# A change to a kernel

A Trainium2 kernel in Tile. Each change is traced through the code before it is run; then its result is given, and at the end why.

## The inputs

From the reference program:

~~~python
D_MODEL = 1024
BATCH = 1
SEQ = 1024
DEPTH = 1
N_META = 16
BLOCK = 128
WINDOW = 128
HEAD_DIM = 64
A_HEADS = D_MODEL // 256
A_V_DIM = 2 * HEAD_DIM
A_WIDTH = A_HEADS * A_V_DIM
B_HEADS = D_MODEL // 128
B_KV_HEADS = max(1, B_HEADS // 4)
B_GROUP = B_HEADS // B_KV_HEADS
B_WIDTH = B_HEADS * HEAD_DIM
D_FF = -(-8 * D_MODEL // (3 * 256)) * 256
EPS = 1e-6
QA_W = A_HEADS * 2 * HEAD_DIM
KA_W = A_HEADS * 2 * HEAD_DIM
VA_W = A_WIDTH
QB_W = B_WIDTH
KB_W = B_KV_HEADS * HEAD_DIM
VB_W = B_KV_HEADS * HEAD_DIM
GATE_W = D_MODEL
PROJ_W = QA_W + KA_W + VA_W + QB_W + KB_W + VB_W + 2 * GATE_W
kernel_name = "hybrid_diffattn_swa_gated_encoder"
_drawn_inputs = setup_inputs
def setup_inputs(seed: int = 0) -> dict:
    key = jax.random.key(seed)
    ks = jax.random.split(key, 20)
    def w(k, shape, fan_in):
        return jax.random.normal(k, shape, jnp.float32) * (fan_in ** -0.5)
    def gain(k, shape):
        return 1.0 + 0.02 * jax.random.normal(k, shape, jnp.float32)
    return {
        "x": jax.random.normal(ks[0], (BATCH, SEQ, D_MODEL), jnp.float32),
        "meta_tokens": jax.random.normal(ks[1], (N_META, D_MODEL), jnp.float32),
        "norm_mix": gain(ks[2], (DEPTH, D_MODEL)),
        "w_in": w(ks[3], (DEPTH, D_MODEL, PROJ_W), D_MODEL),
        "lambda_q1": 0.1 * jax.random.normal(ks[4], (DEPTH, HEAD_DIM), jnp.float32),
        "lambda_k1": 0.1 * jax.random.normal(ks[5], (DEPTH, HEAD_DIM), jnp.float32),
        "lambda_q2": 0.1 * jax.random.normal(ks[6], (DEPTH, HEAD_DIM), jnp.float32),
        "lambda_k2": 0.1 * jax.random.normal(ks[7], (DEPTH, HEAD_DIM), jnp.float32),
        "subln_gain": gain(ks[8], (DEPTH, A_V_DIM)),
        "sink_logits": 0.5 * jax.random.normal(ks[9], (DEPTH, B_HEADS), jnp.float32),
        "w_branch_a": w(ks[10], (DEPTH, A_WIDTH, D_MODEL), A_WIDTH),
        "w_branch_b": w(ks[11], (DEPTH, B_WIDTH, D_MODEL), B_WIDTH),
        "w_out": w(ks[12], (DEPTH, D_MODEL, D_MODEL), D_MODEL),
        "norm_ffn": gain(ks[13], (DEPTH, D_MODEL)),
        "w_ff_gate": w(ks[14], (DEPTH, D_MODEL, D_FF), D_MODEL),
        "w_ff_up": w(ks[15], (DEPTH, D_MODEL, D_FF), D_MODEL),
        "w_ff_down": w(ks[16], (DEPTH, D_FF, D_MODEL), D_FF),
        "norm_final": gain(ks[17], (D_MODEL,)),
    }
def setup_inputs(seed=0):
    import zlib
    import numpy as np
    out = dict(_drawn_inputs(seed))
    spreads = {}
    factors = {'norm_mix': 3.231,
     'lambda_k1': 3.904,
     'lambda_q2': 4.143,
     'subln_gain': 6.242,
     'sink_logits': 64.0,
     'norm_ffn': 3.974,
     'norm_final': 8.264}
    for name, (base, spread) in spreads.items():
        noise = np.random.default_rng([zlib.crc32(name.encode()), seed]).standard_normal(out[name].shape)
        drawn = base * np.exp(spread * noise) if base else spread * noise
        out[name] = __import__('jax').numpy.asarray(drawn.astype(out[name].dtype))
    for name, factor in factors.items():
        out[name] = (out[name] * factor).astype(out[name].dtype)
    return out
~~~

## The kernel

This version passes the check below. Parts that the changes do not touch are left out, as marked.

~~~python
from contextlib import ExitStack
from itertools import chain
import concourse.bass as bass
import concourse.tile as tile
from concourse import mybir
from concourse.masks import make_identity
from concourse._compat import with_exitstack
F32 = mybir.dt.float32
F32R = mybir.dt.float32r
I32 = mybir.dt.int32
AF = mybir.ActivationFunctionType
ALU = mybir.AluOpType
AX = mybir.AxisListType
PSUM = bass.MemoryType.PSUM
DRAM = bass.MemoryType.DRAM
P = 128
S = 1024
D = 1024
NM = 16
L = S + NM
DC = D // P
NT = S // P
HD = 64
AH = 4
BH = 8
BG = 2
FF = 2816
NF = FF // P
EPS = 1e-6
LAMBDA_INIT = 0.2
FAR = 1e32
SC = 5
N_WAIT = 3
PP2 = 2
COMBINE_POOL = (0, 1, 2, 3)
SLOTS = "sgsgsngsgsgstntnt"
S_BUFS = (2, 2)
AT_BUFS = 2
G_BUFS = 2
HOLD = 36
GT_BUFS = 4
WB_BUFS = 3
RAW_BUFS = 2
G_HEAD = 6
G_FIRST = 18
QK_BUFS = 3
W_BUFS = 2
X_BUFS = 2
T_LAG = 1
# ... lines 50 to 56 stand in the diff
def encoder_block(ctx: ExitStack, tc: tile.TileContext, x, meta, norm_mix, w_in, lq1, lk1, lq2, lk2,
                  subln, sink, w_ba, w_bb, w_o, norm_ffn, w_g, w_u, w_d, norm_final, out, dbg=None):
    nc = tc.nc
    x = x[0]
    out = out[0]
    w_in, w_ba, w_bb, w_o = w_in[0], w_ba[0], w_bb[0], w_o[0]
    w_g, w_u, w_d = w_g[0], w_u[0], w_d[0]
    def f32(ap):
        return ap.bitcast(F32)
    def pool(name, side="left", space=None, bufs=1):
        kw = {} if space is None else {"space": space}
        if space is not DRAM:
            kw["reuse_waits"] = "tile"
        cm = tc.tile_pool(name=name, bufs=bufs, side=side, **kw)
        p = cm.__enter__()
        return p, lambda: cm.__exit__(None, None, None)
    const, close_const = pool("const")
    small, close_small = pool("small", bufs=4)
    dram, close_dram = pool("dram", space=DRAM)
    def bank(p, tag, name, bufs):
        return p.tile([P, 512], F32, tag=tag, name=name, bufs=bufs)
    qa_d = [dram.tile([2, P, S], F32, name=f"qa_d{h}") for h in range(AH)]
    ka_d = [dram.tile([2, P, L], F32, name=f"ka_d{h}") for h in range(AH)]
    va_d = [dram.tile([P, 2, 9, P], F32, name=f"va_d{h}") for h in range(AH)]
    g_d = [dram.tile([P, S], F32, name=f"g_d{i}") for i in range(16)]
    ya_d = [dram.tile([P, S], F32, name=f"ya_d{h}") for h in range(4)]
    yb_d = [dram.tile([P, S], F32, name=f"yb_d{h}") for h in range(4)]
    ident = const.tile([P, P], F32, name="ident")
    make_identity(nc, ident)
    ones = const.tile([P, 1], F32, name="ones")
    nc.gpsimd.memset(ones, 1.0)
    neg_half = const.tile([P, 4], F32, name="neg_half")
    nc.gpsimd.memset(neg_half, -0.5)
    def split(hi, lo, src, lo_eng):
        nc.scalar.activation(hi, src, AF.Copy)
        lo_eng.tensor_tensor(lo, src, f32(hi), ALU.subtract)
    def rstd_of(ss, n, parts, name):
        r = small.tile([P, 1], F32, tag="rstd", name=name)
        nc.gpsimd.tensor_scalar(r[:parts], ss, 1.0 / n, EPS, ALU.mult, ALU.add)
        nc.gpsimd.tensor_tensor(r[:parts], r[:parts], neg_half[:parts, 0:1], ALU.pow)
        return r
    def row(p, src, n, name):
        t = p.tile([P, n], F32, name=name, bufs=1)
        nc.sync.dma_start(t, src.broadcast_to([P, n]))
        return t
    def normed(p, src, parts, gain, name, tag="xn", bufs=2, on_pool=False):
        xn = p.tile([P, D], F32, tag=tag, name=f"xn_{name}", bufs=bufs)
        ss = small.tile([P, 1], F32, tag="ss", name=f"ss_{name}")
        nc.scalar.activation(xn[:parts], src, AF.Square, accum_out=ss[:parts])
        r = rstd_of(ss[:parts], D, parts, f"rstd_{name}")
        if on_pool:
            nc.gpsimd.tensor_scalar(xn[:parts], src, r[:parts], 1.0, ALU.mult, ALU.mult)
            nc.gpsimd.tensor_tensor(xn[:parts], xn[:parts], gain[:parts], ALU.mult)
        else:
            nc.vector.scalar_tensor_tensor(xn[:parts], src, r[:parts], gain[:parts], ALU.mult, ALU.mult)
        return xn
    def transposed(pp, xn, parts, hi, lo, at, name):
        for b in range(2):
            pt = pp(f"ptn_{name}_{b}").rearrange("p (c t) -> p c t", c=4)
            for c in range(4):
                k = 4 * b + c
                nc.tensor.transpose(pt[:, c, :parts], xn[:parts, k * P:(k + 1) * P], ident[:parts, :parts])
            h = hi[:, 4 * b:4 * b + 4, at:at + parts]
            nc.scalar.activation(h, pt[:, :, :parts], AF.Copy)
            nc.vector.tensor_tensor(lo[:, 4 * b:4 * b + 4, at:at + parts], pt[:, :, :parts], f32(h), ALU.subtract)
    acon, close_acon = pool("acon", "right")
    hpool, close_hpool = pool("hpool", "right")
    wpool, close_wpool = pool("wpool", "right")
    stage, close_stage = pool("stage", "right")
    psum2 = None
    psum1, close_psum1 = pool("psum1", space=PSUM)
    def pp_bank(name):
        return bank(psum1, "pp", name, 3 if psum1 is not psum2 else PP2)
    hT_hi = hpool.tile([P, DC, L], F32R, name="hT_hi")
    hT_lo = hpool.tile([P, DC, L], F32R, name="hT_lo")
# ... lines 132 to 137 left out
    def prep(col, name, p=None):
        w = wpool.tile([P, DC, P], F32, tag="w", name=f"w_{name}", bufs=2)
        nc.sync.dma_start(w, w_in[:, col:col + P].rearrange("(c p) n -> p c n", p=P))
        p, bufs = (p, 1) if p else (wpool, W_BUFS)
        wh = p.tile([P, DC, P], F32R, tag="wh", name=f"wh_{name}", bufs=bufs)
        wl = p.tile([P, DC, P], F32R, tag="wl", name=f"wl_{name}", bufs=bufs)
        split(wh, wl, w, nc.gpsimd)
        return wh, wl
# ... lines 146 to 152 left out
    def ensure(n):
        while order and len(prepped) < n:
            col = order.pop(0)
            prepped[col] = prep(col, f"c{col}")
    turning_v = []
    def project_steps(col, chunks, name, evac):
        wh, wl = prepped.pop(col)
        terms = [(wh, hT_hi), (wh, hT_lo), (wl, hT_hi)]
        for at, n in chunks:
            ps = pp_bank(f"pp_{name}_{at}")
            for c in range(DC):
                for i, (a, b) in enumerate(terms):
                    nc.tensor.matmul(ps[:, :n], a[:, c, :], b[:, c, at:at + n],
                                     start=(c == 0 and i == 0), stop=(c == DC - 1 and i == 2))
                if c == DC - 1:
                    evac(ps[:, :n], at, n)
                yield
    def project(col, chunks, name, evac):
        ensure(1)
        for i, _ in enumerate(project_steps(col, chunks, name, evac)):
            if i % DC == V_AT and turning_v:
                next(turning_v[0], None)
        ensure(W_BUFS - 1)
    def evac_split(scale, consume):
        def run(ps, at, n):
            st = stage.tile([P, 2, 512], F32R, tag="qk", name="qk_stage", bufs=QK_BUFS)
            hi, lo = st[:, 0, :n], st[:, 1, :n]
            if scale is None:
                nc.scalar.activation(hi, ps, AF.Copy)
                nc.vector.tensor_tensor(lo, ps, f32(hi), ALU.subtract)
            else:
                nc.scalar.activation(hi, ps, AF.Copy, scale=scale)
                nc.vector.scalar_tensor_tensor(lo, ps, scale, f32(hi), ALU.mult, ALU.subtract)
            consume(f32(st), at, n)
        return run
    def project_v(col, name, evac):
        vt = bpool.tile([P, L + NM], F32, tag="vt", name=f"vt_{name}", bufs=1)
        project(col, K_CHUNKS, name, lambda ps, at, n: nc.scalar.copy(vt[:, at:at + n], ps))
        nc.vector.tensor_copy(vt[:, L:L + NM], vt[:, S:L])
        def turn():
            for b in range(3):
                nb = 4 if b < 2 else 1
                kp = P if b < 2 else 2 * NM
                pt = pp_bank(f"pv_{name}_{b}").rearrange("p (c t) -> p c t", c=4)
                for i in range(nb):
                    k = 4 * b + i
                    nc.tensor.transpose(pt[:kp, i, :], vt[:, k * P:k * P + kp], ident)
                evac(pt[:kp, :nb, :], 4 * b, nb, kp)
                yield
        turning_v[:] = [turn()]
    def flush_v():
        for g in turning_v:
            for _ in g:
                pass
    bpool, close_bpool = pool("bpool")
    kb = [bpool.tile([P, 2, NT, 144], F32R, name=f"kb{g}") for g in range(BG)]
    vb = [bpool.tile([P, 9, P], F32R, name=f"vb{g}") for g in range(BG)]
    def kb_consume(st, at, n):
        b0, nb = at // P, n // P
        for g in range(BG):
            rows = slice(64 * g, 64 * g + 64)
            for hl in range(2):
                for var, dst in ((0, slice(64 * hl, 64 * hl + 64)), (1, slice(64 - 64 * hl, 128 - 64 * hl))):
                    nc.sync.dma_start(f32(kb[g])[dst, var, b0:b0 + nb, 0:P],
                                      st[rows, hl, :nb * P].rearrange("p (b k) -> p b k", k=P))
                    if n % P:
                        nc.sync.dma_start(f32(kb[g])[dst, var, :, P:144],
                                          st[rows, hl, nb * P:n].unsqueeze(1).broadcast_to([64, NT, NM]))
    def vb_evac(pt, k0, nb, kp):
        for g in range(BG):
            src = pt[:, :, 64 * g:64 * g + 64]
            hi = vb[g][:kp, k0:k0 + nb, 0:64]
            lo = vb[g][:kp, k0:k0 + nb, 64:128]
            nc.scalar.activation(hi, src, AF.Copy)
            nc.vector.tensor_tensor(lo, src, f32(hi), ALU.subtract)
    def new_qb(g):
        return bpool.tile([P, 4, S], F32R, tag="qb", name=f"qb{g}", bufs=1)
# ... lines 230 to 243 left out
    def attend_b(g, t, qb):
        nm = f"{g}_{t}"
        b0, b1 = max(t - 1, 0), min(t + 2, NT)
# ... lines 247 to 250 left out
        st = bpool.tile([P, 4, 432], F32, tag="bs", name=f"bs_{nm}", bufs=2)
# ... lines 252 to 255 left out
        for r in range(4):
            ps = bank(psum1, "bs", f"bps_{nm}_{r}", 2)
# ... lines 258 to 263 left out
        for r in range(4):
            nc.scalar.activation(st[:, r, :W], st[:, r, :W], AF.Exp, bias=mn[:, r:r + 1], scale=-1.0,
                                 accum_out=dn[:, r:r + 1])
# ... lines 267 to 275 left out
        def finish():
            py = bank(psum1, "by", f"bpy_{nm}", 1)
            blocks = [(k, P, (k - b0) * 144) for k in range(b0, b1)] + [(8, 2 * NM, (t - b0) * 144 + P)]
            for k, kp, o in blocks:
                pt = bank(psum1, "bt", f"bpt_{nm}_{k}", 2).rearrange("p (r t) -> p r t", r=4)
                for r in range(4):
                    nc.tensor.transpose(pt[:kp, r, :], st[:, r, o:o + P] if k < 8 else md[:, r], ident)
                tr = bpool.tile([P, 2, 4, P], F32R, tag="btr", name=f"btr_{nm}_{k}", bufs=4)
                nc.scalar.activation(tr[:kp, 0], pt[:kp], AF.Copy)
                lo = tr[:, 1] if k < 8 else tr[:NM, 0]
                nc.vector.tensor_tensor(lo, pt[:lo.shape[0]], f32(tr[:lo.shape[0], 0]), ALU.subtract)
                for hl in range(2 if k < 8 else 1):
                    nc.tensor.matmul(py, vb[g][:kp, k, :], tr[:kp, hl].rearrange("p r t -> p (r t)"),
                                     start=(k == b0 and hl == 0), stop=(k == 8))
            y1 = bpool.tile([64, 512], F32, tag="by1", name=f"by1_{nm}", bufs=2)
            nc.scalar.copy(y1, py[64:128])
            nc.vector.tensor_tensor(y1, py[0:64], y1, ALU.add)
            for jj in range(2):
                for par in range(2):
                    r = 2 * jj + par
                    nc.sync.dma_start(yb_d[2 * g + jj][64 * par:64 * par + 64, t * P:(t + 1) * P],
                                      y1[:, r * P:(r + 1) * P])
# ... lines 298 to 304 left out
    xts, xns, done, early = {}, {}, [], []
# ... lines 306 to 315 left out
        tag, bufs = ("vt", 1) if i % 3 == 2 else ("bs", 2)
        xns[t] = normed(bpool, xts.pop(t)[:parts], parts, gmix, f"a{t}", tag=tag, bufs=bufs)
# ... lines 318 to 376 left out
    for i in range(2):
        cols = slice(960 * i, 960 * i + 960)
# ... lines 379 to 414 left out
    def project_a(h):
# ... lines 416 to 423 left out
        def va_evac(pt, k0, nb, kp):
            vs = stage.tile([P, 2, 4, P], F32R, tag="qk", name="va_stage", bufs=QK_BUFS)
            hi, lo = vs[:kp, 0, :nb, :], vs[:kp, 1, :nb, :]
# ... lines 427 to 451 left out
    def branch_w(p, o, src, nme):
        w = p.tile([P, 4, P], F32, tag="w", name=f"wbr{nme}_{o}", bufs=2)
        nc.sync.dma_start(w, src[:, o * P:(o + 1) * P].rearrange("(c p) n -> p c n", p=P))
        wh = p.tile([P, 2, 4, P], F32R, tag="wh", name=f"wbh{nme}_{o}", bufs=WB_BUFS)
        split(wh[:, 0], wh[:, 1], w, nc.gpsimd)
        return wh
    def branch_mm(ps, w, src, tk):
        for j in range(4):
            for n, (a, b) in enumerate(((0, 0), (0, 1), (1, 0))):
                nc.tensor.matmul(ps, w[:, a, j, :], src[j][:, b, tk],
                                 start=(j == 0 and n == 0), stop=(j == 3 and n == 2))
    def gate_steps():
        for i in range(16):
            def g_evac(ps, at, n, i=i):
                st = gstage.tile([P, 512], F32, tag="g", name="gate_stage", bufs=G_BUFS)
                nc.scalar.copy(st, ps)
                nc.sync.dma_start(g_d[i][:, at:at + n], st)
            ensure(1)
            col = (C_GB if i < 8 else C_GA) + (i % 8) * P
            for _ in project_steps(col, Q_CHUNKS, f"g{i}", g_evac):
                yield
            ensure(W_BUFS - 1)
    close_stage()
    gstage, close_stage = pool("gstage", "right")
# ... lines 476 to 478 left out
    def load_a(h):
        p = apool
        qs, ks = [None, None], [None, None]
        for m in (1, 0):
            q = qs[m] = p.tile([P, S], F32R, tag=f"q{m}", name=f"aq{h}_{m}")
            k = ks[m] = p.tile([P, 2, L], F32R, tag=f"k{m}", name=f"ak{h}_{m}")
# ... lines 485 to 493 left out
    def scores_a(h, t, ld, s):
        slope = 2.0 ** -(2 * (h + 1))
        qs, ks, _ = ld
        nm = f"{h}_{t}"
        mn = small.tile([P, 2, 4], F32, tag="amn", name=f"amn_{nm}")
        dn = small.tile([P, 2], F32, tag="adn", name=f"adn_{nm}")
        u0 = 896 - t * P
        for m in (1, 0):
            s[m] = apool.tile([P, L + 2 * NM], F32, tag=f"s{m}", name=f"as{m}_{nm}", bufs=S_BUFS[m])
            low = far_a
            for i, (k0, n) in enumerate(A_CHUNKS):
                ps = bank(psum2, "sc", f"aps_{nm}_{m}_{k0}", SC)
                for vv in range(2):
                    nc.tensor.matmul(ps[:, :n], qs[m][:, t * P:(t + 1) * P], ks[m][:, vv, k0:k0 + n],
                                     start=(vv == 0), stop=(vv == 1))
                parts = [(k0, min(k0 + n, S), dist[:, u0 + k0:u0 + min(k0 + n, S)])]
                if k0 + n > S:
                    parts.insert(0, (S, L, no_dist))
                for j, (a, b, far_by) in enumerate(parts):
                    nc.vector.tensor_tensor_reduce(s[m][:, a:b], ps[:, a - k0:b - k0], far_by, slope, low,
                                                   ALU.add, ALU.min, mn[:, m, i + j:i + j + 1])
                    low = mn[:, m, i + j:i + j + 1]
                if i < 2:
                    yield
            nc.scalar.activation(s[m][:, 0:L], s[m][:, 0:L], AF.Exp, bias=low, scale=-1.0, accum_out=dn[:, m:m + 1])
            nc.vector.reciprocal(dn[:, m:m + 1], dn[:, m:m + 1])
            if m:
                (nc.gpsimd if t % 4 in COMBINE_POOL else nc.vector).tensor_scalar(
                    s[1][:, 0:L], s[1][:, 0:L], dn[:, 1:2], neglam, ALU.mult, ALU.mult)
            yield
        nc.vector.scalar_tensor_tensor(s[0][:, 0:L], s[0][:, 0:L], dn[:, 0:1], s[1][:, 0:L], ALU.mult, ALU.add)
        nc.gpsimd.tensor_copy(s[0][:, L:L + 2 * NM].rearrange("p (a k) -> p a k", a=2),
                              s[0][:, S:L].unsqueeze(1).broadcast_to([P, 2, NM]))
    def transpose_a(h, t, s, at_):
        i = t % 2
        for b in range(3):
            nb = 4 if b < 2 else 1
            kp = P if b < 2 else 3 * NM
            pt = bank(psum2, "sc", f"apt_{h}_{t}_{b}", SC).rearrange("p (k t) -> p k t", k=4)
            for j in range(nb):
                k = 4 * b + j
                nc.tensor.transpose(pt[:kp, j, :], s[:, k * P:k * P + kp], ident)
            hi = at_[:kp, 4 * b:4 * b + nb, 0, i * P:(i + 1) * P]
            lo = at_[:, 4 * b:4 * b + nb, 1, i * P:(i + 1) * P] if b < 2 else hi[:NM]
            nc.scalar.activation(hi, pt[:kp, :nb], AF.Copy)
            nc.vector.tensor_tensor(lo, pt[:lo.shape[0], :nb], f32(hi)[:lo.shape[0]], ALU.subtract)
            yield
    def values_a(h, t, v, at_, py):
        cols = slice(t % 4 // 2 * 256, t % 4 // 2 * 256 + 256)
        for part in range(3):
            for k in range(3 * part, 3 * part + 3):
                kp = P if k < 8 else 3 * NM
                for j, (a, b) in enumerate(((0, 0), (0, 1), (1, 0)) if k < 8 else ((0, 0),)):
                    nc.tensor.matmul(py[:, cols], v[:kp, a, k, :], at_[:kp, k, b, :],
                                     start=(k == 0 and j == 0), stop=(k == 8))
            yield
    def normed_a(h, c, py):
        nm = f"{h}_{c}"
        ysq = apool.tile([P, 512], F32, tag="ysq", name=f"ysq_{nm}", bufs=1)
        nc.scalar.activation(ysq, py, AF.Square)
        yg = apool.tile([P, 512], F32, tag="yg", name=f"yg_{nm}", bufs=2)
        nc.scalar.activation(yg, py, AF.Copy, scale=gsub)
        yield
        pst = bank(psum2, "sc", f"apst_{nm}", SC)
        for i in range(4):
            nc.tensor.matmul(pst[:, i:i + 1], ysq[:, i * P:(i + 1) * P], ones, start=True, stop=True)
        f = small.tile([P, 4], F32, tag="af", name=f"af_{nm}", bufs=2)
        nc.vector.tensor_scalar(f, pst[:, 0:4], 1.0 / P, EPS, ALU.mult, ALU.add)
        nc.gpsimd.tensor_tensor(f, f, neg_half, ALU.pow)
        for _ in range(N_WAIT):
            yield
        pf = bank(psum2, "sc", f"apf_{nm}", SC)
        for i in range(4):
            nc.tensor.transpose(pf[:, i * P:(i + 1) * P], f[:, i:i + 1].broadcast_to([P, P]), ident)
        nc.vector.tensor_tensor(yg, yg, pf, ALU.mult)
        nc.sync.dma_start(ya_d[h][:, c * 512:c * 512 + 512], yg)
        yield
    gates = gate_steps()
    n_gates = [256 - HOLD]
    def fill(n):
        while n > 0 and n_gates[0] > 0:
# ... lines 575 to 577 left out
    def turn(done):
        h, t, s, at_, v = done
        yield from transpose_a(h, t, s[0], at_)
    def later(done):
        h, t, s, at_, v = done
        if t % 4 == 1:
            acc[0] = bank(psum2, "acc", f"apy_{h}_{t}", 1)
        yield from values_a(h, t, v, at_, acc[0])
        if t % 4 == 3:
            yield from normed_a(h, t // 4, acc[0])
    order_pe = tc.manual_schedule(engines={mybir.EngineType.PE})
    order_pe.__enter__()
    tiles, turning, tail = [], iter(()), []
    def step_tail():
        while tail and next(tail[0], True):
            tail.pop(0)
    for n in range(AH * NT + T_LAG):
        scoring, turning = iter(()), iter(())
        if n < AH * NT:
            h, t = divmod(n, NT)
# ... lines 598 to 600 left out
            if t % 2 == 0:
                at_ = apool.tile([P, 9, 2, 256], F32R, tag="at", name=f"at{h}_{t}", bufs=AT_BUFS)
            s = [None, None]
            tiles.append((h, t, s, at_, ld[2]))
            scoring = scores_a(h, t, ld, s)
        if n >= T_LAG:
            turning = turn(tiles[n - T_LAG])
        for what in SLOTS:
            if what == "s":
                next(scoring, None)
            elif what == "t":
                next(turning, None)
            elif what == "n":
                step_tail()
            else:
                fill(1)
        for _ in scoring:
            pass
        for _ in turning:
            pass
        if n >= T_LAG and tiles[n - T_LAG][1] % 2:
            tail.append(later(tiles[n - T_LAG]))
    n_gates[0] += HOLD
    while tail:
        step_tail()
        fill(4)
    order_pe.__exit__(None, None, None)
    close_apool()
    fill(1000)
    ypool, close_ypool = pool("ypool")
    close_psum2()
    close_stage()
    close_wpool()
    close_hpool()
    close_acon()
# ... lines 636 to 646 stand in the diff
    def load_y(p, src, nme):
        ys = []
        for j in range(4):
            raw = ypool.tile([P, S], F32, tag="raw", name=f"raw_{nme}{j}", bufs=RAW_BUFS)
            nc.sync.dma_start(raw, src[j])
            ys.append(p.tile([P, 2, S], F32R, name=f"{nme}{j}"))
            split(ys[j][:, 0], ys[j][:, 1], raw, nc.vector)
        return ys
    yb = load_y(ybpool, yb_d, "yb")
    def gated(i, o, half, w, src):
        tk = slice(half * 512, half * 512 + 512)
        gt = ypool.tile([P, 512], F32, tag="gt", name=f"gt_{i}_{o}_{half}", bufs=GT_BUFS)
        nc.sync.dma_start(gt, g_d[8 * i + o][:, tk])
        nc.scalar.activation(gt, gt, AF.Sigmoid)
        ps = ps_bank(f"ppa_{o}_{half}_{i}")
        branch_mm(ps, w, src, tk)
        return gt, ps, tk
    for o in range(DC):
        w = first_w[o] if o < 2 else branch_w(ypool, o, w_bb, "b")
        for half in range(2):
            gt, ps, tk = gated(0, o, half, w, yb)
            nc.vector.tensor_tensor(tb[:, o, tk], gt, ps, ALU.mult)
    close_yb()
    yapool, close_ya = pool("yapool")
    ya = load_y(yapool, ya_d, "ya")
    mpool, close_mpool = pool("mpool", "right")
    mT = mpool.tile([P, DC, 2, S], F32R, name="mT")
    for o in range(DC):
        w = branch_w(ypool, o, w_ba, "a")
        for half in range(2):
            gt, ps, tk = gated(1, o, half, w, ya)
# ... lines 678 to 703 stand in the diff
        cols = slice(q * 256, q * 256 + 256)
# ... lines 705 to 711 stand in the diff
        out_proj(t, 0)
    prep_wo(2)
    for t in range(NT):
        out_proj(t, 1)
# ... lines 716 to 824 stand in the diff
        'w_ff_up', 'w_ff_down', 'norm_final']
_OUTS = [((1, 1024, 1024), 'float32')]
def kernel(**inputs):
    import numpy as _np
    import concourse.bacc as _bacc
# ... lines 830 to 836 stand in the diff
        arrays[f"in_{name}_dram"] = a
        args.append(nc.dram_tensor(f"in_{name}_dram", a.shape, _mybir.dt.from_np(a.dtype), kind="ExternalInput").ap())
    for i, (shape, dtype) in enumerate(_OUTS):
        dt = _mybir.dt.from_np(_np.dtype(dtype))
        args.append(nc.dram_tensor(f"out_{i}_dram", shape, dt, kind="ExternalOutput").ap())
    with _tile.TileContext(nc, **SCHED) as tc:
        encoder_block(tc, *args)
    r = _run(nc, [arrays], core_ids=[0])
    got = tuple(r.results[0][f"out_{i}_dram"] for i in range(len(_OUTS)))
    return got[0]
~~~

## The check

Each version is built for the chip and then run in the instruction-level simulator with its race detector on. The run must end, and the outputs must be finite and agree with the reference within bounds. A version can fail by a data race, a semaphore race, a deadlock, NaN or inf, wrong values, a read of memory that it has not written, or a refusal by the build. The simulator fills memory that was never written with NaN and refuses most reads of bytes that still belong to an earlier tile. Tile gives a tile its slot at its first write; tiles of one tag take their slots in the order in which the code first writes them, while other ready work may be reordered; a deadlock over slots is found when the kernel is built. The race detector takes semaphore waits and drains, with what follows from them, as order. Queue order serves between TensorE's matmuls and transposes, except in the row-tile case below; on another engine it does not order a compute instruction's write after an earlier compute instruction's read, whatever the distance. It also counts as data races, when nothing orders them, two engines on one PSUM bank and 32-partition quadrant, reads included; two matmuls from different row tiles of one tiling mode into one bank and quadrant; and two Pool instructions in which different Q7 cores both read or both write the same 16 partitions, the cores being counted from each operand's start partition. A wait on an engine's compute instruction covers its earlier compute instructions. Most reads of SBUF or PSUM bytes last written under another tensor's name are refused, padding included.

## Change 1, to the kernel above

~~~diff
--- before.py
+++ after.py
@@ -50,7 +50,16 @@
 V_AT = 2
 LAG = 2
 E_STEPS = 1
-GROUP = 2
+OP_BUFS = 8
+RING_RAW = 5
+PAD = 224
+P_BUFS = 5
+S_TMP = 4
+C_BUFS = 8
+AHEAD = 7
+D_AHEAD = 4
+STAGGER = 3
+NJ = NF // 2
 SCHED = dict(schedule_with_timeline_sim=True)
 C_QA, C_KA, C_VA, C_QB, C_KB, C_VB, C_GA, C_GB = 0, 512, 1024, 1536, 2048, 2176, 2304, 3328
 @with_exitstack
@@ -636,11 +645,27 @@
     psum3, close_psum3 = pool("psum3", space=PSUM)
     def ps_bank(name):
         return bank(psum3, "bank", name, 8)
+    pad, close_pad = pool("pad", "right")
+    pad.tile([P, PAD // 4], F32, name="pad")
     ring, close_ring = pool("ring", "right")
-    opool, close_opool = pool("opool", "right")
-    def ring_tile(name):
-        return ring.tile([P, 2, 2, DC, P], F32R, tag="w", name=name, bufs=2)
-    wohs = [ring_tile(f"woh_{q}") for q in range(2)]
+    def op_tile(name):
+        return ring.tile([P, 2, 512], F32R, tag="op", name=name, bufs=OP_BUFS)
+    def raw_tile(name):
+        return ring.tile([P, 1024], F32, tag="raw", name=name, bufs=RING_RAW)
+    wos = {}
+    def prep_wo(q):
+        cols = slice(q * 256, q * 256 + 256)
+        pieces = []
+        for c in range(0, DC, 4):
+            w = raw_tile(f"wo_{q}_{c}").rearrange("p (c n) -> p c n", n=256)
+            nc.sync.dma_start(w, w_o[c * P:(c + 4) * P, cols].rearrange("(c p) n -> p c n", p=P))
+            for i in range(2):
+                wh = op_tile(f"woh_{q}_{c}_{i}").rearrange("p a (c n) -> p a c n", n=256)
+                split(wh[:, 0], wh[:, 1], w[:, 2 * i:2 * i + 2], nc.gpsimd)
+                pieces.append(wh)
+        wos[q] = pieces
+    prep_wo(0)
+    prep_wo(1)
     tb = ypool.tile([P, DC, S], F32, name="tb")
     ybpool, close_yb = pool("ybpool")
     first_w = [branch_w(ypool, o, w_bb, "b") for o in range(2)]
@@ -678,26 +703,20 @@
             nc.vector.tensor_tensor(gt, gt, ps, ALU.mult)
             nc.gpsimd.tensor_tensor(gt, gt, tb[:, o, tk], ALU.add)
             split(mT[:, o, 0, tk], mT[:, o, 1, tk], gt, nc.vector)
-    wos = []
-    def prep_wo(q):
-        cols = slice(q * 256, q * 256 + 256)
-        wh = (wohs[q] if q < 2 else ring_tile(f"woh_{q}")).rearrange("p a b c n -> p a (b c n)").rearrange("p a (c n) -> p a c n", n=256)
-        for c in range(0, DC, 4):
-            w = ring.tile([P, 4, 256], F32, tag="xn", name=f"wo_{q}_{c}", bufs=X_BUFS)
-            nc.sync.dma_start(w, w_o[c * P:(c + 4) * P, cols].rearrange("(c p) n -> p c n", p=P))
-            split(wh[:, 0, c:c + 4], wh[:, 1, c:c + 4], w, nc.gpsimd)
-        wos.append(wh)
-    prep_wo(0)
-    prep_wo(1)
     close_ya()
     close_ypool()
+    opool, close_opool = pool("opool", "right")
+    bops, close_bops = pool("bops")
+    pcopy, close_pcopy = pool("pcopy")
     h2pool, close_h2 = pool("h2pool")
+    def half_op(p, name):
+        return p.tile([P, 2, 4, 512], F32R, name=name)
+    def p_tile(name):
+        return pcopy.tile([P, 512], F32, tag="pc", name=name, bufs=P_BUFS)
+    b11, b21, b22 = (half_op(bops, n) for n in ("b11", "b21", "b22"))
     h2 = h2pool.tile([P, NT, D], F32, name="h2")
     for t in range(NT):
         nc.sync.dma_start(h2[:, t, :], x[t * P:(t + 1) * P, :])
-    hnpool, close_hn = pool("hnpool")
-    hn_hi = hnpool.tile([P, DC, S], F32R, name="hn_hi")
-    hn_lo = hnpool.tile([P, DC, S], F32R, name="hn_lo")
     gffn = row(opool, norm_ffn, D, "gffn")
     def out_proj(t, q):
         ps = ps_bank(f"po_{q}_{t}")
@@ -705,7 +724,7 @@
         tk = slice(t * P, (t + 1) * P)
         for c in range(DC):
             for n, (a, b) in enumerate(((0, 0), (0, 1), (1, 0))):
-                nc.tensor.matmul(ps[:, :256], mT[:, c, a, tk], wos[q][:, b, c, :],
+                nc.tensor.matmul(ps[:, :256], mT[:, c, a, tk], wos[q][c // 2][:, b, c % 2, :],
                                  start=(c == 0 and n == 0), stop=(c == DC - 1 and n == 2))
         nc.vector.tensor_tensor(h2[:, t, cols], h2[:, t, cols], ps[:, :256], ALU.add)
     for t in range(NT):
@@ -716,109 +735,302 @@
     prep_wo(3)
     for t in range(NT):
         out_proj(t, 2)
-    def prep_ff(f):
-        wh = ring_tile(f"wff_{f}")
-        for i, src in enumerate((w_g, w_u)):
-            w = ring.tile([P, DC, P], F32, tag="xn", name=f"wf{i}_{f}", bufs=X_BUFS)
-            nc.sync.dma_start(w, src[:, f * P:(f + 1) * P].rearrange("(c p) n -> p c n", p=P))
-            split(wh[:, i, 0], wh[:, i, 1], w, nc.gpsimd)
-        return wh
-    ahead = prep_ff(0)
-    xns = {}
+    raws, temps = {}, {}
+    def load_unit(i, fp):
+        src = (w_g, w_u)[i]
+        for kh in range(2):
+            w = raw_tile(f"wf{i}_{fp}_{kh}").rearrange("p (c n) -> p c n", n=256)
+            nc.sync.dma_start(w, src[kh * 512:kh * 512 + 512, fp * 256:fp * 256 + 256].rearrange("(c p) n -> p c n", p=P))
+            raws[i, fp, kh] = w
+    def s_tile(name):
+        return spool.tile([P, 4, P], F32, tag="s", name=name, bufs=S_TMP)
+    def weights(i, fp, p):
+        if p == 1:
+            load_unit(i, fp)
+        nm = f"{i}_{fp}_{p}"
+        a11, a21 = raws[i, fp, 0][:, :, 0:P], raws[i, fp, 0][:, :, P:256]
+        a12, a22 = raws[i, fp, 1][:, :, 0:P], raws[i, fp, 1][:, :, P:256]
+        if p == 6:
+            s1, s2 = s_tile(f"s1_{nm}"), s_tile(f"s2_{nm}")
+            nc.vector.tensor_tensor(s1, a21, a22, ALU.add)
+            nc.vector.tensor_tensor(s2, s1, a11, ALU.subtract)
+            temps[i, fp] = s1, s2
+            src = s2
+        elif p == 5:
+            src = temps[i, fp][0]
+        elif p == 7:
+            src = s_tile(f"s3_{nm}")
+            nc.vector.tensor_tensor(src, a11, a21, ALU.subtract)
+        elif p == 3:
+            src = s_tile(f"s4_{nm}")
+            nc.vector.tensor_tensor(src, a12, temps[i, fp][1], ALU.subtract)
+        else:
+            src = {1: a11, 2: a12, 4: a22}[p]
+        op = op_tile(f"wop_{nm}").rearrange("p a (c n) -> p a c n", n=P)
+        split(op[:, 0], op[:, 1], src, nc.gpsimd)
+        return op
+    a_d = {p: [dram.tile([P, 512], F32, name=f"aop_{p}_{j}") for j in range(NJ)] for p in (1, 2, 6, 5, 7, 3, 4)}
+    h2_d = [dram.tile([P, D], F32, name=f"h2_d{t}") for t in range(NT)]
+    first, rest = (1, 2), (6, 5, 7, 3, 4)
+    order_f = [(fp, p, i) for fp in (0, 1) for p in first for i in range(2)]
+    order_f += [(fp, p, i) for fp in (0, 1) for p in rest for i in range(2)]
+    order_f += [(fp, p, i) for fp in range(2, NJ) for p in first + rest for i in range(2)]
+    steps = [("f", s) for s in order_f] + [("d", (p, j)) for p in first + (3, 6, 5, 7, 4) for j in range(NJ)]
+    ops, prepared = {}, [0]
+    def prepare(n):
+        while prepared[0] < min(n, len(steps)):
+            kind, s = steps[prepared[0]]
+            ops[kind, s] = weights(s[2], s[0], s[1]) if kind == "f" else down_ops(*s)
+            prepared[0] += 1
+    xns, b12 = {}, {}
     def turn_f(t):
-        transposed(ps_bank, xns.pop(t), P, hn_hi, hn_lo, t * P, f"f{t}")
+        xn = xns.pop(t)
+        cols = slice(t // 2 * P, t // 2 * P + P)
+        for b in range(2):
+            pt = ps_bank(f"ptn_f{t}_{b}").rearrange("p (c t) -> p c t", c=4)
+            for c in range(4):
+                k = 4 * b + c
+                nc.tensor.transpose(pt[:, c, :], xn[:, k * P:(k + 1) * P], ident)
+            if t % 2 and b == 0:
+                b12[t // 2] = p_tile(f"b12_{t}").rearrange("p (c t) -> p c t", c=4)
+                nc.scalar.copy(b12[t // 2], pt)
+            else:
+                op = b22 if t % 2 else (b11, b21)[b]
+                nc.scalar.activation(op[:, 0, :, cols], pt, AF.Copy)
+                nc.vector.tensor_tensor(op[:, 1, :, cols], pt, f32(op[:, 0, :, cols]), ALU.subtract)
     order_pe = tc.manual_schedule(engines={mybir.EngineType.PE})
     order_pe.__enter__()
     for t in range(NT):
         out_proj(t, 3)
         if t >= LAG:
             turn_f(t - LAG)
-        xns[t] = normed(ring, h2[:, t, :], P, gffn, f"f{t}", bufs=X_BUFS)
+        xn = raw_tile(f"xn_f{t}")
+        ss = small.tile([P, 1], F32, tag="ss", name=f"ss_f{t}")
+        nc.scalar.activation(xn, h2[:, t, :], AF.Square, accum_out=ss)
+        r = rstd_of(ss, D, P, f"rstd_f{t}")
+        nc.vector.scalar_tensor_tensor(xn, h2[:, t, :], r, gffn, ALU.mult, ALU.mult)
+        nc.sync.dma_start(h2_d[t], h2[:, t, :])
+        xns[t] = xn
+        if t == NT - 1:
+            prepare(4)
+    turn_f(NT - 2)
+    turn_f(NT - 1)
+    close_opool()
     close_mpool()
-    close_opool()
-    gpool, close_gpool = pool("gpool", "right")
-    def prep_down(f):
-        wd = gpool.tile([P, D], F32, tag="wd", name=f"wd_{f}", bufs=2)
-        nc.sync.dma_start(wd, w_d[f * P:(f + 1) * P, :])
-        wdh = gpool.tile([P, 2, D], F32R, tag="wdh", name=f"wdh_{f}", bufs=GROUP + 1)
-        split(wdh[:, 0], wdh[:, 1], wd, nc.gpsimd)
-        return wdh
-    def gate_up(f, ws, act):
-        for half in range(2):
-            tk = slice(half * 512, half * 512 + 512)
-            pgu = [ps_bank(f"pgu_{f}_{half}_{i}") for i in range(2)]
-            for i in range(2):
-                for c in range(DC):
-                    for n, (a, b) in enumerate(((0, hn_hi), (0, hn_lo), (1, hn_hi))):
-                        nc.tensor.matmul(pgu[i], ws[:, i, a, c, :], b[:, c, tk],
-                                         start=(c == 0 and n == 0), stop=(c == DC - 1 and n == 2))
-                if i == 0:
-                    yield
-            sg = gpool.tile([P, 512], F32, tag="sg", name=f"sg_{f}_{half}", bufs=2)
-            nc.scalar.activation(sg, pgu[0], AF.Silu)
-            nc.vector.tensor_tensor(sg, sg, pgu[1], ALU.mult)
-            split(act[:, 0, tk], act[:, 1, tk], sg, nc.vector)
-            yield
-    def down(g0, acts, wds, t, after=None):
-        tk = slice(t * P, (t + 1) * P)
-        last = len(acts) - 1
-        for half in range(2):
-            cols = slice(half * 512, half * 512 + 512)
-            ps = ps_bank(f"pd_{g0}_{t}_{half}")
-            for i, (act, wdh) in enumerate(zip(acts, wds)):
-                for n, (a, b) in enumerate(((0, 0), (0, 1), (1, 0))):
-                    nc.tensor.matmul(ps, act[:, a, tk], wdh[:, b, cols],
-                                     start=(i == 0 and n == 0), stop=(i == last and n == 2))
-            nc.vector.tensor_tensor(h2[:, t, cols], h2[:, t, cols], ps, ALU.add)
-            if after:
-                after(half, cols)
+    close_h2()
+    topool, close_topool = pool("topool", "right")
+    spool, close_spool = pool("spool")
+    cpool, close_cpool = pool("cpool")
+    def c_tile(name):
+        return cpool.tile([P, 512], F32, tag="c", name=name, bufs=C_BUFS)
+    t_ops = {p: half_op(topool, f"t_{p}") for p in (5, 6, 7, 4)}
+    b_ops = {1: b11, 2: b21, 3: b22, **t_ops}
+    def tokens(p, u, src):
+        cols = slice(u * P, u * P + P)
+        split(t_ops[p][:, 0, :, cols], t_ops[p][:, 1, :, cols], src, nc.gpsimd)
+    def less(out, op, u, sub, flip=False):
+        cols = slice(u * P, u * P + P)
+        hi, lo = f32(op[:, 0, :, cols]), f32(op[:, 1, :, cols])
+        if flip:
+            nc.vector.tensor_tensor(out, sub, hi, ALU.subtract)
+            nc.vector.tensor_tensor(out, out, lo, ALU.subtract)
+        else:
+            nc.vector.tensor_tensor(out, hi, sub, ALU.subtract)
+            nc.vector.tensor_tensor(out, out, lo, ALU.add)
+    def four(t):
+        return t.rearrange("p (c t) -> p c t", c=4)
+    t2s = []
+    for u in range(4):
+        t1, t2 = four(c_tile(f"t1_{u}")), four(c_tile(f"t2_{u}"))
+        less(t1, b11, u, b12[u], flip=True)
+        less(t2, b22, u, t1)
+        tokens(6, u, t2)
+        tokens(5, u, t1)
+        t2s.append(t2)
+    for u in range(4):
+        t3 = four(c_tile(f"t3_{u}"))
+        less(t3, b22, u, b12[u])
+        tokens(7, u, t3)
+    for u in range(4):
+        t4 = four(c_tile(f"t4_{u}"))
+        less(t4, b21, u, t2s[u])
+        tokens(4, u, t4)
+    st = {}
+    def product_f(fp, p, i):
+        op, b = ops.pop(("f", (fp, p, i))), b_ops[p]
+        u = st.setdefault((i, fp), {})
+        nm = f"{i}_{fp}"
+        which = {1: "b1", 6: "b1", 7: "b1", 4: "b1", 2: "b2", 5: "b3", 3: "b3"}[p]
+        if p in (1, 2, 5):
+            u[which] = ps_bank(f"pg_{nm}_{p}")
+        ps = u[which]
+        for c in range(4):
+            for n, (x, y) in enumerate(((0, 0), (0, 1), (1, 0))):
+                nc.tensor.matmul(ps, op[:, x, c, :], b[:, y, c, :], start=(p in (1, 2, 5) and c == 0 and n == 0),
+                                 stop=(p in (4, 2, 3) and c == 3 and n == 2), skip_group_check=True)
+        g = st.setdefault(("c", fp), {})
+        def result(key, src, other=None):
+            if i == 0:
+                c = g[key] = c_tile(f"c_{nm}_{key}")
+                if other is not None:
+                    nc.vector.tensor_tensor(c, src, other, ALU.add)
+                    src = c
+                nc.scalar.activation(c, src, AF.Silu)
+            else:
+                if other is not None:
+                    nc.vector.tensor_tensor(other, src, other, ALU.add)
+                    src = other
+                nc.vector.tensor_tensor(g[key], g[key], src, ALU.mult)
+        if p in (1, 5):
+            u[p] = p_tile(f"p{p}_{nm}")
+            nc.scalar.copy(u[p], ps)
+        elif p == 6:
+            u[p] = p_tile(f"u2_{nm}")
+            nc.scalar.copy(u[p], ps)
+        elif p == 2:
+            result("11", ps, u[1])
+        elif p == 7:
+            result("22", ps, u[5])
+        elif p == 3:
+            result("12", ps, u[6])
+        else:
+            result("21", ps)
+            if i:
+                a11, a21, a12, a22 = g["11"], g["12"], g["21"], g["22"]
+                nc.sync.dma_start(a_d[1][fp], a11)
+                s1, s2, s3, s4 = (c_tile(f"as{k}_{fp}") for k in range(1, 5))
+                nc.gpsimd.tensor_tensor(s1, a21, a22, ALU.add)
+                nc.sync.dma_start(a_d[4][fp], a22)
+                nc.gpsimd.tensor_tensor(s3, a11, a21, ALU.subtract)
+                nc.sync.dma_start(a_d[7][fp], s3)
+                nc.gpsimd.tensor_tensor(s2, s1, a11, ALU.subtract)
+                nc.sync.dma_start(a_d[5][fp], s1)
+                nc.sync.dma_start(a_d[6][fp], s2)
+                nc.gpsimd.tensor_tensor(s4, a12, s2, ALU.subtract)
+                nc.sync.dma_start(a_d[2][fp], a12)
+                nc.sync.dma_start(a_d[3][fp], s4)
+    wt = {}
+    def down_ops(p, j):
+        nm = f"{p}_{j}"
+        ra = raw_tile(f"ra_{nm}")
+        nc.sync.dma_start(ra[:, 0:512], a_d[p][j])
+        if p in (1, 2, 3):
+            rb = raw_tile(f"rb_{nm}")
+            if p == 3:
+                for k in range(2):
+                    nc.sync.dma_start(rb[:, 512 * k:512 * k + 512], w_d[(2 * j + k) * P:(2 * j + k + 1) * P, 512:])
+                src = rb[:, 512:]
+                late.append(lambda: nc.vector.tensor_tensor(wt[7][:, j], rb[:, 512:], rb[:, 0:512], ALU.subtract))
+            else:
+                nc.sync.dma_start(rb, w_d[(2 * j + p - 1) * P:(2 * j + p) * P, :])
+                src = rb[:, 0:512]
+                if p == 1:
+                    late.append(lambda: nc.vector.tensor_tensor(wt[5][:, j], rb[:, 512:], rb[:, 0:512], ALU.subtract))
+                else:
+                    def both():
+                        nc.vector.tensor_tensor(wt[6][:, j], rb[:, 512:], wt[5][:, j], ALU.subtract)
+                        nc.vector.tensor_tensor(wt[4][:, j], rb[:, 0:512], wt[6][:, j], ALU.subtract)
+                    late.append(both)
+        else:
+            src = wt[p][:, j]
+        oa, ob = op_tile(f"oa_{nm}"), op_tile(f"ob_{nm}")
+        split(oa[:, 0], oa[:, 1], ra[:, 0:512], nc.gpsimd)
+        split(ob[:, 0], ob[:, 1], src, nc.vector)
+        return oa, ob
+    late = []
+    nf = len(order_f)
+    for n in range(nf):
+        prepare(n + AHEAD if n + AHEAD < nf else nf + (n + AHEAD - nf) // 2)
+        product_f(*steps[n][1])
+    close_cpool()
+    close_spool()
+    close_topool()
+    close_pcopy()
+    close_bops()
+    ypool, close_y = pool("ypool2")
+    y = ypool.tile([P, NT, D], F32, name="y")
+    for t in range(NT):
+        nc.sync.dma_start(y[:, t, :], h2_d[t])
+    wtpool, close_wt = pool("wtpool")
+    for p in (5, 6, 7, 4):
+        wt[p] = wtpool.tile([P, NJ, 512], F32, name=f"wt_{p}")
+    upool, close_u = pool("upool")
+    us = [upool.tile([P, 512], F32, name=f"u_{u}") for u in range(4)]
+    nfin = row(upool, norm_final.rearrange("(o n) -> o n", o=1), D, "nfin")
+    sums, outs = {}, {}
+    def add(t, half, src, eng=None):
+        cols = slice(half * 512, half * 512 + 512)
+        (eng or nc.vector).tensor_tensor(y[:, t, cols], y[:, t, cols], src, ALU.add)
+    def square(t, half):
+        cols = slice(half * 512, half * 512 + 512)
+        if t not in sums:
+            sums[t] = small.tile([P, 2], F32, tag="ss2", name=f"ss_o{t}")
+            outs[t] = upool.tile([P, D], F32, tag="o", name=f"o_{t}", bufs=4)
+        nc.scalar.activation(outs[t][:, cols], y[:, t, cols], AF.Square, accum_out=sums[t][:, half:half + 1])
     def finish(t):
-        p, tag, bufs = (gpool, "wd", 2) if t % 2 else (ring, "xn", X_BUFS)
-        o = p.tile([P, D], F32, tag=tag, name=f"o_{t}", bufs=bufs)
-        ss = small.tile([P, 2], F32, tag="ss2", name=f"ss_o{t}")
-        def square(half, cols):
-            nc.scalar.activation(o[:, cols], h2[:, t, cols], AF.Square, accum_out=ss[:, half:half + 1])
-        down(g0, acts, wds, t, square)
+        ss, o = sums[t], outs[t]
         r = small.tile([P, 1], F32, tag="rstd", name=f"rstd_o{t}")
         nc.vector.tensor_tensor(r, ss[:, 0:1], ss[:, 1:2], ALU.add)
         nc.vector.tensor_scalar(r, r, 1.0 / D, EPS, ALU.mult, ALU.add)
         nc.gpsimd.tensor_tensor(r, r, neg_half[:, 0:1], ALU.pow)
-        if t < NT - 1:
-            if t in (0, 2, 4):
-                nc.scalar.activation(o, h2[:, t, :], AF.Copy, scale=r)
-                nc.gpsimd.tensor_tensor(o, o, nfin, ALU.mult)
-            else:
-                nc.vector.scalar_tensor_tensor(o, h2[:, t, :], r, nfin, ALU.mult, ALU.mult)
-            nc.sync.dma_start(out[t * P:(t + 1) * P, :], o)
+        for i in range(2):
+            cols = slice(i * 512, i * 512 + 512)
+            nc.vector.scalar_tensor_tensor(o[:, cols], y[:, t, cols], r, nfin[:, cols], ALU.mult, ALU.mult)
+            nc.sync.dma_start(out[t * P:(t + 1) * P, cols], o[:, cols])
+    def evict(p, u, ps):
+        even, odd = 2 * u, 2 * u + 1
+        if p == 1:
+            nc.scalar.copy(us[u], ps)
+            add(even, 0, ps)
+        elif p == 2:
+            add(even, 0, ps)
+            square(even, 0)
+        elif p == 3:
+            add(even, 1, ps)
+        elif p == 6:
+            nc.vector.tensor_tensor(us[u], us[u], ps, ALU.add)
+            add(even, 1, us[u], nc.gpsimd)
+            add(odd, 0, us[u], nc.gpsimd)
+            add(odd, 1, us[u], nc.gpsimd)
+        elif p == 5:
+            add(even, 1, ps)
+            add(odd, 1, ps)
+            square(even, 1)
+            finish(even)
+        elif p == 7:
+            add(odd, 1, ps)
+            add(odd, 0, ps)
+            square(odd, 1)
         else:
-            for i in range(2):
-                cols = slice(i * 512, i * 512 + 512)
-                nc.vector.scalar_tensor_tensor(o[:, cols], h2[:, t, cols], r, nfin[:, cols], ALU.mult, ALU.mult)
-                nc.sync.dma_start(out[t * P:(t + 1) * P, cols], o[:, cols])
-    acts, wds, g0 = [], [], 0
-    late = list(range(NT - LAG, NT))
-    for f in range(NF):
-        ws, ahead = ahead, None
-        wds.append(prep_down(f))
-        acts.append(gpool.tile([P, 2, S], F32R, tag="act", name=f"act_{f}", bufs=GROUP + 1))
-        for _ in gate_up(f, ws, acts[-1]):
-            if late:
-                turn_f(late.pop(0))
-        if f == 0:
-            order_pe.__exit__(None, None, None)
-        if f + 1 < NF:
-            ahead = prep_ff(f + 1)
-        if len(acts) < GROUP and f + 1 < NF:
-            continue
-        if f + 1 == NF:
-            nfin = row(gpool, norm_final.rearrange("(o n) -> o n", o=1), D, "nfin")
-        for t in range(NT):
-            if f + 1 < NF:
-                down(g0, acts, wds, t)
-            else:
-                finish(t)
-        acts, wds, g0 = [], [], f + 1
-    for close in (close_gpool, close_ring, close_hn, close_h2, close_psum3, close_dram, close_small, close_const):
+            add(odd, 0, ps)
+            square(odd, 0)
+            finish(odd)
+    def product_d(p, j, us_, ps):
+        oa, ob = ops["d", (p, j)]
+        for u in us_:
+            for n, (a, b) in enumerate(((0, 0), (0, 1), (1, 0))):
+                nc.tensor.matmul(ps[u], oa[:, a, u * P:(u + 1) * P], ob[:, b, :],
+                                 start=(j == 0 and n == 0), stop=(j == NJ - 1 and n == 2))
+    for n in range(nf, len(steps)):
+        p, j = steps[n][1]
+        if j == 0:
+            ps = [ps_bank(f"pd_{p}_{u}") for u in range(4)]
+        prepare(n + D_AHEAD)
+        while late:
+            late.pop(0)()
+        if p == 4 and j >= NJ - STAGGER:
+            if j == NJ - 1:
+                for u in range(4):
+                    for k in range(NJ - STAGGER, NJ):
+                        product_d(p, k, [u], ps)
+                    evict(p, u, ps[u])
+        else:
+            product_d(p, j, range(4), ps)
+            if j == NJ - 1:
+                for u in range(4):
+                    evict(p, u, ps[u])
+    order_pe.__exit__(None, None, None)
+    for close in (close_u, close_wt, close_y, close_ring, close_pad, close_psum3, close_dram, close_small, close_const):
         close()
 _INS = ['x', 'meta_tokens', 'norm_mix', 'w_in', 'lambda_q1', 'lambda_k1', 'lambda_q2', 'lambda_k2',
         'subln_gain', 'sink_logits', 'w_branch_a', 'w_branch_b', 'w_out', 'norm_ffn', 'w_ff_gate',
@@ -830,7 +1042,7 @@
     import concourse.tile as _tile
     from concourse import mybir as _mybir
     from concourse.bass_utils import run_bass_kernel_spmd as _run
-    nc = _bacc.Bacc("TRN2", target_bir_lowering=False, num_devices=1)
+    nc = _bacc.Bacc("TRN2", target_bir_lowering=False, num_devices=1, dynamic_dma_scratch_size=1024)
     arrays, args = {}, []
     for name in _INS:
         a = _np.ascontiguousarray(inputs[name])
~~~

### Trace

1. Hunks in order.
 - Constants: `GROUP` goes; `OP_BUFS = 8`, `RING_RAW = 5`, `P_BUFS = 5`, `S_TMP = 4`, `C_BUFS = 8`, `AHEAD = 7`, `D_AHEAD = 4`, `STAGGER = 3`, `NJ = 11` arrive.
 - Right side: `pad` and a new `ring` with tags "op" ([P,2,512], 8 slots) and "raw" ([P,1024], 5 slots). `prep_wo` moves up and gives four pieces per q.
 - `opool`, `bops`, `pcopy` and the three half operands replace `hnpool`; `out_proj` indexes `wos[q][c // 2][:, b, c % 2, :]`.
 - The gate and up products become seven block products each: `load_unit`, `weights`, `order_f`, `prepare`, `turn_f`, `product_f`, with tags "s" (4), "c" (8), "pc" (5) and the 8 "bank" slots of `psum3`.
 - Activations go through DRAM tiles `a_d`; `down_ops`, `product_d`, `evict`, `finish` form the down projection, and `h2` goes through `h2_d`.
 - `dynamic_dma_scratch_size=1024` in the constructor.

2. Is the indexing of w_o right? A piece (c, i) holds chunks c+2i and c+2i+1, and pieces are appended for c=0,4 and i=0,1, so piece c//2, entry c%2 is chunk c. Chunk 5 is piece 2, entry 1. Eight pieces for q=0,1 fill the 8 "op" slots; `prep_wo(2)` waits for the q=0 readers, which stand earlier in the code. It closes.

3. Is the block algebra right? Features by k: `a11`, `a21` from kh=0, `a12`, `a22` from kh=1. `turn_f` sends even tiles to b11, b21 and odd ones to b12, b22. Then t1=b12-b11, t2=b22-t1, t3=b22-b12, and `less(t4, b21, u, t2s[u])` gives b21-t2. Bank "b1" runs P1, +P6, +P7, +P4, and since t4 is negated the final sum is C21. "12" is P5+P3 plus the copy of P1+P6; "22" is "b1" after P7 plus P5; "11" is P2+P1. All four agree with the Winograd form.

4. Can the PSUM accumulation lose bits? `start=` is set only for p in (1,2,5), each on a fresh bank, and p=6, 7, 4 continue in "b1". The PSUM page of the Trainium skill allows a synchronised read of a partial sum in mid-group, and Vector or Scalar reads do not change the bits. Banks: fp 0 and 1 take 8 in the opening (b1, b2 for two i each). `b3` of fp 0 needs one free; the `b2` banks are free after result "11". From a free list this closes.

5. Does `prepare(4)` use a name not yet bound? Steps 0..3 are (0,1,0), (0,1,1), (0,2,0), (0,2,1), with p=1 and 2 only, so `s_tile` and `spool` are not touched. `spool` is bound before the product loop. It closes.

6. Now the "raw" slots. `load_unit` runs at p==1 and writes two raw tiles, kh=0 and kh=1. `order_f` begins with `for fp in (0, 1) for p in first for i in range(2)`. First writes of "raw" in code order after `xn_f7` are therefore:
 - (i0,fp0) kh0, kh1; (i1,fp0) kh0, kh1;
 - (i0,fp1) kh0, kh1; (i1,fp1) kh0, kh1.

 That is eight tiles. The first four need slots beside xn_f6 and xn_f7; those two go free after `turn_f(6)` and `turn_f(7)`, which need no raw tile. With 5 slots, four go to fp 0 and the fifth to (i0,fp1) kh0. The sixth, (i0,fp1) kh1, needs one of these five released.

7. What releases each of the five? A tile goes free after all its accessors.
 - (i0,fp0) kh0 holds a11, a21: read by the p=1 split, by s1 and s2 at p=6, and last by `nc.vector.tensor_tensor(src, a11, a21, ALU.subtract)` at p=7.
 - (i0,fp0) kh1 holds a12, a22: last read is the p=4 split.
 - The i1 pair of fp 0: the same, one step later.
 - (i0,fp1) kh0: last read at p=7 of fp 1.

 So the earliest release is s3 of step (0,7,0).

8. Can s3 of (0,7,0) run ahead of the waiting load, being Vector work? Its output is an "s" tile. The "s" first writes are s1, s2 of (0,6,0), s1, s2 of (0,6,1), then s3 of (0,7,0): the fifth for `S_TMP = 4`. It needs s1 or s2 released. s1 of i0 is read by s2 and by the split of step (0,5,0); s2 is read by the split of (0,6,0) and by s4. The i1 ones wait on (0,5,1) or later. So s3 waits at least for the "op" tile of (0,5,0).

9. Can the "op" tile of (0,5,0) be written before fp 1's? Code order of "op" first writes is fp0 (1,i0),(1,i1),(2,i0),(2,i1), then fp1 (1,i0),(1,i1),(2,i0),(2,i1), then (0,6,0),(0,6,1),(0,5,0). Tiles of one tag are first written in that order, so (0,5,0) stands behind step (1,1,1), whose split reads a11 of (i1,fp1) kh0, the seventh raw tile, and behind (1,2,0), which reads `a12` in (i0,fp1) kh1, the sixth.

10. The ring is closed: raw (i0,fp1) kh1 waits for a raw slot; the earliest slot waits for s3 of (0,7,0); s3 waits for an "s" slot; that waits for the "op" tile of (0,5,0); that waits behind the "op" tile of (1,2,0); and that reads raw (i0,fp1) kh1. No other holder of a raw tile can leave earlier: all five holders are listed in step 7, and xn tiles are already gone. The free "op" slots do not help, since the order within the tag blocks, not the count. Tensor order agrees: `product_f` for fp 1's first pairs also precedes fp 0's rest.

11. Could `AHEAD` alter this? `prepare(n + AHEAD)` only sets where the instructions are emitted; steps are always taken as `steps[prepared[0]]`, in one order. Steps 4..11 come in the same sequence, so it does not.

12. Remaining places, briefly. From fp=2 on, each fp has four raw tiles in use and one spare, which is a lighter load, but this point is not reached. "c" has t1 and t2 filling 8 slots, and t1 is released by Pool splits without products. "pc": the four `b12` tiles are freed by the t1 and t3 subtractions, which need no product. In `down_ops` the `late` closures capture local `rb` and `j`, and `wt` is filled before `late` is run. No read before a write appears there.

13. Weighing: the slot cycle in steps 6 to 10 does not depend on timing and is met by the scheduler while the kernel is built, before any simulated value exists. Nothing printed earlier fails before it. The forecast is a deadlock over slots, from five "raw" slots against the eight tiles that the fp 0/fp 1 opening keeps live.

Verdict before the run: it deadlocks (chance of passing: 7 in 100).

### Result

The version deadlocked.

~~~text
DeadlockException: Deadlock detected!
Tile wf0_1_1_8870 (needed by I-8871, InstDMACopy from kernel.py::743) is waiting for a slot of tag 'raw' of pool 'ring' (bufs=5); all of that tag's slots are held by wf0_0_0_8724, wf0_0_1_8726, wf0_1_0_8868, wf1_0_0_8731, wf1_0_1_8733.
Tile s3_0_0_7_8999 (needed by I-9000, InstTensorTensor from kernel.py::763) is waiting for a slot of tag 's' of pool 'spool' (bufs=4); all of that tag's slots are held by s1_0_0_6_8918, s1_1_0_6_8941, s2_0_0_6_8919, s2_1_0_6_8942.
If the tiles on a line above must be live at the same time, raise bufs= for their tag or give some of them another tag.
  line 1054, in kernel: with _tile.TileContext(nc, **SCHED) as tc:
~~~

## Trying a fix

Steps 6 to 10 found this: `wf0_1_1` is the sixth of eight opening loads, its five holders fill `raw` (bufs=5), and `s3_0_0_7` faces four held `s` slots. `order_f` must finish one pair before opening another; three more `raw` slots would add 12 KiB beside `mT`, `tb` and `ya`.

~~~diff
--- before.py
+++ after.py
@@ -773,7 +773,5 @@
     h2_d = [dram.tile([P, D], F32, name=f"h2_d{t}") for t in range(NT)]
     first, rest = (1, 2), (6, 5, 7, 3, 4)
-    order_f = [(fp, p, i) for fp in (0, 1) for p in first for i in range(2)]
-    order_f += [(fp, p, i) for fp in (0, 1) for p in rest for i in range(2)]
-    order_f += [(fp, p, i) for fp in range(2, NJ) for p in first + rest for i in range(2)]
+    order_f = [(fp, p, i) for fp in range(NJ) for p in first + rest for i in range(2)]
     steps = [("f", s) for s in order_f] + [("d", (p, j)) for p in first + (3, 6, 5, 7, 4) for j in range(NJ)]
     ops, prepared = {}, [0]
~~~

Each pair now holds four `raw` tiles and one is spare; its p=7 and p=4 reads precede the next pair's operands. The first six operands and (0,5,0), (0,5,1) fit eight `op` slots, freeing both s1 tiles for s3. Banks peak at six per pair and no space is added. A fault later in the down projection could still be hidden, but its `raw`, `op` and bank counts close when recounted. Chance of passing: 85 in 100.

The patched version passed the check.

The run confirms that finishing each pair first removes the slot cycle and exposes no later fault; it was not run on a chip. The patch cures the fault. It gives up pair 1's first four products before pair 0's p=6. "`order_f` must finish one pair before opening another" is too strong: p=1 and p=2 read columns `0:P` alone, so a smaller opening load could also serve.

## Why change 1 failed

The deciding rule, that tiles of one tag are first written in code order, comes from the check's stated rules: a free slot does not let a later tile pass an earlier one that waits for its input. Before the change, `prep_ff` loaded a raw weight tile and its `split` followed at once as that tile's last reader, so no raw tile's release waited for a later unit's operands.

On a chip. The build stops while the instructions are being ordered, so no program exists and nothing reaches a chip.

The trace in hindsight. Steps 6 to 10 decided it; the message shows their two waits, though not step 9's "op" link, which rests on the code. One side remark is false. Step 1 says "`opool`, `bops`, `pcopy` and the three half operands replace `hnpool`"; `opool` stands in the old code and is only moved, while `bops`, `pcopy`, `b11`, `b21`, `b22` are new. Its "a new `ring`" is loose in the same way: the line that opens `ring` is unchanged, and only its tags are new. Recounted and sound: eight opening raw tiles, four pieces per q, eight opening banks. No step guessed at left-out lines. Step 3's algebra and step 4's accumulation are not run in the failing version; the patched version keeps both and passes the simulator, but no longer has step 4's opening of two pairs.

To carry over. When a change reorders work so that a second unit's loads precede the first unit's remaining steps, count the tiles of each tag live at that point, and follow every release through the code order of the other tags it needs.
